# A change to a kernel

A Trainium2 kernel in Tile for eight cores. Each change is traced through the code before it is run; then its result is given, and at the end why.

## The inputs

From the reference program:

~~~python
D_MODEL = 1024
BATCH = 1
SEQ = 1024
DEPTH = 1
N_META = 16
CHUNK = 128
PAD = CHUNK - N_META
HEAD_DIM = 64
SB_HEADS = 4
SB_W = SB_HEADS * HEAD_DIM
SSD_HEADS = 8
SSD_W = SSD_HEADS * HEAD_DIM
SSD_GROUPS = 2
SSD_STATE = 128
SSD_CONV = 4
SSD_CONV_DIM = SSD_W + 2 * SSD_GROUPS * SSD_STATE
HG_HEADS = 4
HG_DK = 64
HG_DV = 64
HG_W = HG_HEADS * HG_DV
D_MIX = SB_W + SSD_W + HG_W
D_FF = 4 * D_MODEL
EPS = 1e-6
TINY = 1e-30
IN_SIZES = (SB_W, SB_W, SB_W,
            SSD_W, SSD_W, SSD_GROUPS * SSD_STATE, SSD_GROUPS * SSD_STATE, SSD_HEADS,
            HG_HEADS * HG_DK, HG_HEADS * HG_DK, HG_W, HG_W)
D_IN = 3 * SB_W + 2 * SSD_W + 2 * SSD_GROUPS * SSD_STATE + SSD_HEADS + 2 * HG_HEADS * HG_DK + 2 * HG_W
kernel_name = 'hymba_sb_ssd_hgrn2_block'
_first_inputs = setup_float32
_narrow_inputs = setup_float32
~~~

The reference program's inputs, by name, type and shape, before any split over the cores:

~~~text
x: bfloat16 [1, 1024, 1024]
meta_tokens: bfloat16 [16, 1024]
hg_lb_logits: bfloat16 [1, 256]
norm_mix_w: bfloat16 [1, 1024]
w_in: bfloat16 [1, 1024, 3336]
sb_q_norm: bfloat16 [1, 64]
sb_k_norm: bfloat16 [1, 64]
sb_out_norm: bfloat16 [1, 4, 64]
ssd_conv_w: bfloat16 [1, 4, 1024]
ssd_conv_b: bfloat16 [1, 1024]
ssd_dt_bias: bfloat16 [1, 8]
ssd_A_log: bfloat16 [1, 8]
ssd_D: bfloat16 [1, 8]
ssd_norm_w: bfloat16 [1, 2, 256]
hg_out_norm: bfloat16 [1, 4, 64]
w_out: bfloat16 [1, 1024, 1024]
norm_mlp_w: bfloat16 [1, 1024]
w_up: bfloat16 [1, 1024, 4096]
w_down: bfloat16 [1, 4096, 1024]
~~~

## The kernel

This version passes the check below. Parts that the changes do not touch are left out, as marked.

~~~python
import ml_dtypes
import numpy as np
import concourse.bass as bass
from concourse import mybir
from concourse.replica_groups import get_cc_xor_peer_info
F32 = mybir.dt.float32
BF = mybir.dt.bfloat16
ACT = mybir.ActivationFunctionType
ALU = mybir.AluOpType
AX = mybir.AxisListType
GROUPS = [list(range(8))]
EPS = 1e-6
NEG = -1e30
NT = 147
OWN = 19
LOG_TINY = 69.07755278982137
NUP = 4
HG_LEVELS = [64, 32, 16, 8, 4, 2, 1]
LOG_EXP = "natural_log_exp_and_others"
# ... lines 20 to 57 left out
def _body(tc, ins, outs):
    nc = tc.nc
    out = outs[0]
    V, A, G, T, SY = nc.vector, nc.scalar, nc.gpsimd, nc.tensor, nc.sync
    with tc.sbuf_pool(name="sb", bufs=1) as sb, tc.psum_pool(name="ps", bufs=1) as pp:
# ... lines 63 to 66 left out
        S = maker(sb)
        pe = tc.sbuf_pool(name="early", bufs=1)
        SE = maker(pe.__enter__())
        def P(shape, dt=F32):
            return pp.tile(shape, dt, name="bank", tag="bank", bufs=5)
        def X(shape, dt=F32):
            return pp.tile(shape, dt, name="aux", tag="aux", bufs=3)
# ... lines 74 to 91 left out
        hgbuf = S([128, 3072], F32, "hgbuf")
# ... lines 93 to 97 left out
        A.dma_start(out=ht[:], in_=head_d[:, :])
        ident, blk, mean_ = ht[:, 0:128], ht[:, 128:256], ht[:, 256:384]
        A.preload_act_table_set(LOG_EXP)
        nw = SE([16, 128], BF, "nw")
        G.dma_start(out=nw[0:8, :], in_=ins["norm_mix_w"][0].rearrange("(t p) -> t p", p=128))
        G.dma_start(out=nw[8:16, :], in_=ins["norm_mlp_w"][0].rearrange("(t p) -> t p", p=128))
        x2 = SE([19, 1024], BF, "x2")
        G.dma_start(out=x2[0:16, :], in_=ins["meta_tokens"][:, :])
        small = SE([34, 128], BF, "small")
        G.dma_start(out=small[32:33, :].rearrange("o (a b) -> o a b", a=2), in_=ins["sb_q_norm"][:, :].unsqueeze(1).to_broadcast([1, 2, 64]))
        G.dma_start(out=small[33:34, :].rearrange("o (a b) -> o a b", a=2), in_=ins["sb_k_norm"][:, :].unsqueeze(1).to_broadcast([1, 2, 64]))
        G.dma_start(out=small[0:32, :], in_=ins["ssd_conv_w"][0].rearrange("j (t p) -> (j t) p", p=128))
        cb8 = SE([128, 128], BF, "cb8")
        V.memset(cb8[:], 0.0)
        G.dma_start(out=cb8[0:8, :], in_=ins["ssd_conv_b"][0].rearrange("(t p) -> t p", p=128))
        b8 = S([128, 24], BF, "b8")
        G.dma_start(out=b8[:, 0:8], in_=ins["ssd_dt_bias"][0:1, :].to_broadcast([128, 8]))
        G.dma_start(out=b8[:, 8:16], in_=ins["ssd_A_log"][0:1, :].to_broadcast([128, 8]))
        G.dma_start(out=b8[:, 16:24], in_=ins["ssd_D"][0:1, :].to_broadcast([128, 8]))
# ... lines 117 to 125 left out
        cc = S([128, 32], F32, "cc")
        def load_w(t, c0, n, ks):
            for k in ks:
                SY.dma_start(out=t[:, k, :], in_=w_in[0, k * 128 : (k + 1) * 128, c0 : c0 + n])
        tf = S([128, f32cat.shape[1]], F32, "tf")
        tab = S([128, cat.shape[1]], BF, "tab")
# ... lines 132 to 136 left out
        SY.dma_start(out=cc[:], in_=core_d[bass.ds(pid, 1), :].to_broadcast([128, 32]))
        triu, onesf = tf[:, 0:128], tf[:, 128:256]
        reset10 = tf[:, 256:336]
# ... lines 140 to 142 left out
        for k, v in parts.items():
            pos[k] = tab[:, o : o + v.shape[1]]
            o += v.shape[1]
# ... lines 146 to 149 left out
        nssd = S([128, 512], BF, "nssd")
        nhg = S([128, 256], BF, "nhg")
        wo = S([128, 8, 1024], BF, "wo")
        def load_up(tile, g):
            for k in range(0, 8, 2):
                SY.dma_start(out=tile[:, k : k + 2, :], in_=ins["w_up"][0, k * 128 : (k + 2) * 128, g * 512 : (g + 1) * 512].rearrange("(k p) n -> p k n", p=128))
        wup = {}
        for g in range(NUP):
            wup[g] = S([128, 8, 512], BF, "wup%d" % g)
        def load_later():
            for k in range(0, 8, 2):
# ... lines 161 to 167 stand in the diff
            A.activation(dst, src, ACT.Ln, bias=eps[0 : src.shape[0], :], scale=scale)
            A.activation(dst, dst, ACT.Exp, scale=-0.5)
        diag = SE([128, 8, 4, 128], BF, "diag")
        zt = diag[:, 0].rearrange("p a b -> p (a b)")
        V.memset(zt, 0.0)
        def warm(n):
            pz_ = P([128, 512])
            for _ in range(n):
                T.matmul(pz_[:], lhsT=zt[:, 0:128], rhs=zt, start=True, stop=True)
        warm(8)
        dtr = S([128, 16], F32, "dtr")
# ... lines 179 to 193 stand in the diff
        V.tensor_copy(out=nwc[:], in_=pt[:])
        pxo = [X([128, 4, 128], BF) for _ in range(2)]
        for k in range(8):
            T.transpose(pxo[k // 4][:, k % 4, :], xo[:, k * 128 : (k + 1) * 128], ident)
        pxm = X([128, 8, 19])
        for k in range(8):
            T.matmul(pxm[:, k, :], lhsT=x2[:, k * 128 : (k + 1) * 128], rhs=sel[:], start=True, stop=True, skip_group_check=True)
        warm(2)
        orow = S([128, 1024], BF, "orow")
        msr = S([128, 2], F32, "msr")
        V.memset(msr[:], 1.0)
        V.scalar_tensor_tensor(out=orow[:], in0=xo[:], scalar=1.0, in1=xo[:], op0=ALU.mult, op1=ALU.mult, accum_out=msr[:, 0:1])
# ... lines 206 to 208 left out
        V.tensor_tensor(out=ym[:], in0=pxm[:], in1=nwc[:, 0:8].unsqueeze(2).to_broadcast([128, 8, 19]), op=ALU.mult)
        V.scalar_tensor_tensor(out=orow[0:19, :], in0=x2[:], scalar=1.0, in1=x2[:], op0=ALU.mult, op1=ALU.mult, accum_out=msr[0:19, 1:2])
        A.activation(xh[:, 0, OWN:NT], pxo[0][:, 0, :], ACT.Copy, scale=nwc[:, 0:1])
        A.activation(xh[:, 1, OWN:NT], pxo[0][:, 1, :], ACT.Copy, scale=nwc[:, 1:2])
        A.activation(xh[:, :, 0:OWN], ym[:], ACT.Copy)
        for k in range(2, 8):
            A.activation(xh[:, k, OWN:NT], pxo[k // 4][:, k % 4, :], ACT.Copy, scale=nwc[:, k : k + 1])
        mrh = S([128, 2], BF, "mrh")
        mrl = S([128, 2], BF, "mrl")
        rsqrt(msr[:], msr[:], 1.0 / 1024)
        for k in range(8):
            V.scalar_tensor_tensor(out=xl[:, k, OWN:NT], in0=pxo[k // 4][:, k % 4, :], scalar=nwc[:, k : k + 1], in1=xh[:, k, OWN:NT], op0=ALU.mult, op1=ALU.subtract)
            if k == 0:
                V.tensor_tensor(out=xl[:, :, 0:OWN], in0=ym[:], in1=xh[:, :, 0:OWN], op=ALU.subtract)
            if k == 3:
                V.tensor_copy(out=mrh[:], in_=msr[:])
                V.tensor_tensor(out=mrl[:], in0=msr[:], in1=mrh[:], op=ALU.subtract)
# ... lines 226 to 234 left out
        def proj_pass(ps, c0, lo_col, src, ts=(0, 1)):
            for t in ts:
                for k in range(8):
                    w = wqkv[:, k, c0 + t * 128 : c0 + (t + 1) * 128]
                    T.matmul(ps[:, t, :], lhsT=w, rhs=src[:, k, lo_col:NT], start=(k == 0 and t == 0 and src is xh), stop=(k == 7 and src is xl), skip_group_check=True)
        def scale_rows(ps, lo_col, name):
            n = NT - lo_col
            nrm = SE([128, 2, n], F32, "n" + name)
            V.tensor_tensor(out=nrm[:], in0=ps[:], in1=rbc[:, lo_col:NT].unsqueeze(1).to_broadcast([128, 2, n]), op=ALU.mult)
# ... lines 244 to 260 left out
        pt = P([128, 34], BF)
        T.transpose(pt[:], small[:], ident[0:34, 0:34])
        cols = S([128, 34], F32, "cols")
        V.tensor_copy(out=cols[:], in_=pt[:])
# ... lines 265 to 275 left out
        V.tensor_tensor(out=xn[:, :, 0:OWN], in0=ym[:], in1=rbc[:, 0:OWN].unsqueeze(1).to_broadcast([128, 8, OWN]), op=ALU.mult)
        rk = head_rsqrt(sqk, NT)
        proj_pass(pqr, 0, OWN, xl)
        V.scalar_tensor_tensor(out=nk[:], in0=nk[:], scalar=cols[:, 33:34], in1=rk, op0=ALU.mult, op1=ALU.mult)
        V.tensor_copy(out=mk[:, :, 0, :], in_=nk[:, :, OWN:NT])
        V.tensor_tensor(out=mk[:, :, 1, :], in0=nk[:, :, OWN:NT], in1=mk[:, :, 0, :], op=ALU.subtract)
        def row_proj(ps, w, c0, n, own=True):
# ... lines 283 to 289 left out
        every = S([128, 8, 768], BF, "every")
        with tc.collective(replica_groups=GROUPS, shared_outs=[every[:]], sems=2) as co:
            co.remote_dma_broadcast_einops(every[:, :, 0:512], mine[:, 0:512], remote_sem=co.sems[0], repeat="R p f -> S p R f")
# ... lines 293 to 297 left out
            co.remote_dma_broadcast_einops(every[:, :, 512:768], mine[:, 512:768], remote_sem=co.sems[1], repeat="R p f -> S p R f")
# ... lines 299 to 302 left out
            co.wait_inc(co.sems[0], 16, acquire=[every[:, :, 0:512]])
            co.wait_inc(co.sems[1], 16, acquire=[every[:, :, 512:768]])
# ... lines 305 to 307 left out
        V.tensor_scalar(out=qwc[:], in0=cols[:, 32:33], scalar1=0.125, scalar2=None, op0=ALU.mult)
        V.tensor_copy(out=km[:, :, 0, :], in_=nk[:, :, 0:16])
        V.tensor_tensor(out=km[:, :, 1, :], in0=nk[:, :, 0:16], in1=km[:, :, 0, :], op=ALU.subtract)
        rq = head_rsqrt(sqq, 128)
        V.scalar_tensor_tensor(out=nq[:], in0=nq[:], scalar=qwc[:], in1=rq, op0=ALU.mult, op1=ALU.mult)
        V.tensor_copy(out=qh[:], in_=nq[:])
        V.tensor_tensor(out=ql[:], in0=nq[:], in1=qh[:], op=ALU.subtract)
# ... lines 315 to 321 left out
        V.tensor_scalar(out=cb8[:], in0=cb8[:], scalar1=0.5, scalar2=None, op0=ALU.mult)
# ... lines 323 to 329 left out
        def d_step(k):
            st, sp_ = k == 0, k == 7
# ... lines 332 to 342 left out
        def z_pair(slots, out_aps, biases, n, diag_mask=False):
# ... lines 344 to 348 left out
            for si, kap in enumerate(slots):
                for hp in range(2):
                    for khl, qt in ((0, qh), (1, qh), (0, ql)):
                        for par, z in ((0, za), (1, zb)):
                            r0, r1 = par * 64, par * 64 + 64
                            first = khl == 0 and qt is qh and not diag_mask
                            T.matmul(z[:, si, hp, :], lhsT=kap[r0:r1, hp, khl, :], rhs=qt[r0:r1, hp, :], start=first, stop=(qt is ql), skip_group_check=diag_mask)
            for si in range(len(slots)):
                for par, z in ((0, za), (1, zb)):
                    kw = {} if biases[si] is None else dict(bias=biases[si])
                    A.activation(out_aps[si][:, par * 256 : par * 256 + 256].rearrange("p (a b) -> p a b", a=2), z[:, si], ACT.Softplus, **kw)
        ek = every[:, :, 0:512].rearrange("p r (a b c) -> p r a b c", a=2, b=2)
        def z_slots(s0, s1):
            z_pair([ek[:, s] for s in range(s0, s1)], [sp[:, s, :] for s in range(s0, s1)], [cc[:, 2 + s : 3 + s] for s in range(s0, s1)], 128)
# ... lines 363 to 367 left out
        V.tensor_tensor(out=dtr[:, 0:8], in0=pdt[:, 0:8], in1=b8[:, 0:8], op=ALU.add)
        V.tensor_tensor(out=dtr[0:16, 8:16], in0=pdm[0:16, :], in1=b8[0:16, 0:8], op=ALU.add)
# ... lines 370 to 372 left out
        A.activation(nl[:], pf[:], ACT.Softplus, scale=-1.0)
        graw = SE([128, 256], F32, "graw")
        V.tensor_copy(out=graw[:], in_=pg)
        vim = S([16, 256], BF, "vim")
        A.activation(vim[:], pim[0:16, :], ACT.Copy)
        dt, dtm = dt2[:, 0:8], dt2[0:16, 8:16]
        pa = S([128, 8], F32, "pa")
        V.tensor_tensor(out=pa[:], in0=dt, in1=aneg[:], op=ALU.mult)
        pam = S([16, 8], F32, "pam")
        V.tensor_tensor(out=pam[:], in0=dtm, in1=aneg[0:16, :], op=ALU.mult)
        nah = S([128, 8], BF, "nah")
        V.tensor_scalar(out=nah[:], in0=pa[:], scalar1=-1.0, scalar2=None, op0=ALU.mult)
        nal = S([128, 8], BF, "nal")
        V.scalar_tensor_tensor(out=nal[:], in0=pa[:], scalar=-1.0, in1=nah[:], op0=ALU.mult, op1=ALU.subtract)
        vi = S([128, 256], BF, "vi")
        V.tensor_copy(out=vi[:], in_=pi)
        qraw = SE([128, 2, 128], F32, "qraw")
        V.tensor_copy(out=qraw[:], in_=pq[:])
        spf = S([128, 2, NT], F32, "spf")
        V.tensor_tensor(out=spf[:], in0=pf[:], in1=nl[:], op=ALU.add)
        kg = S([128, 2, NT], BF, "kg")
        G.tensor_scalar(out=nsb[:], in0=nsb[:], scalar1=-1.0, scalar2=None, op0=ALU.mult)
        G.tensor_scalar(out=nssd[:], in0=nssd[:], scalar1=0.5, scalar2=None, op0=ALU.mult)
        G.tensor_scalar(out=nhg[:], in0=nhg[:], scalar1=0.25, scalar2=None, op0=ALU.mult)
        make_diag(G, (3,))
        qg = S([128, 2, 2, 128], BF, "qg")
        G.memset(qg[:], 0.0)
        dec = [S([128, 4, 128], F32, "dec%d" % g) for g in range(2)]
        def decay_matrix(g):
            sgm = X([128, 4, 128])
            T.matmul(sgm[:], lhsT=ident, rhs=neg.unsqueeze(1).to_broadcast([128, 4, 128]), start=True, stop=False, skip_group_check=True)
            for j in range(4):
                h = g * 4 + j
# ... lines 406 to 419 stand in the diff
        T.matmul(pc[0:16, 24:32], lhsT=onesf[0:16, 0:16], rhs=pam[:], start=True, stop=True)
        cn = S([128, 2, 128], F32, "cn")
        V.tensor_scalar(out=nl[:], in0=nl[:], scalar1=LOG_TINY, scalar2=None, op0=ALU.min)
        for t in range(2):
            V.tensor_tensor_scan(out=cn[:, t, :], data0=onesf, data1=nl[:, t, OWN:NT], initial=0.0, op0=ALU.mult, op1=ALU.add)
        cm = S([128, 2, 16], F32, "cm")
        for t in range(2):
            V.tensor_tensor_scan(out=cm[:, t, :], data0=onesf[:, 0:16], data1=nl[:, t, 0:16], initial=0.0, op0=ALU.mult, op1=ALU.add)
        acs = S([128, 16], F32, "acs")
        V.tensor_copy(out=acs[:], in_=pc[:, 0:16])
        acm = S([16, 16], F32, "acm")
        V.tensor_copy(out=acm[:], in_=pc[0:16, 16:32])
        wend = S([128, 8], F32, "wend")
        V.tensor_tensor(out=wend[:], in0=acs[:, 0:8], in1=acs[:, 8:16], op=ALU.subtract)
        wendm = S([16, 8], F32, "wendm")
        V.tensor_tensor(out=wendm[:], in0=acm[:, 0:8], in1=acm[:, 8:16], op=ALU.subtract)
# ... lines 436 to 443 stand in the diff
        for n, b in enumerate(HG_LEVELS):
            cv = cnf.rearrange("p (m c) -> p m c", c=2 * b)
            dv = dl[:, n, :].rearrange("p (m c) -> p m c", c=2 * b)
            nb = 256 // (2 * b)
            mid = cv[:, :, b - 1 : b].to_broadcast([128, nb, b])
# ... lines 449 to 454 stand in the diff
        ee = SE([128, 2, 144], BF, "ee")
        A.activation(ee[:], de[:], ACT.Exp, scale=-1.0)
# ... lines 457 to 462 stand in the diff
        sg = S([128, 256], F32, "sg")
        A.activation(sg[:], graw[:], ACT.Tanh, scale=0.5)
        ea = S([128, 8], F32, "ea")
        A.activation(ea[:], acs[:, 0:8], ACT.Exp, scale=-1.0)
        ggs, ws = {}, {}
        order = [7, 6, 5, 4, 3, 2, 1, 0, 8]
        abf = abuf[:].bitcast(F32)
        def gexp(n):
            s = order[n]
            np_ = 16 if s == 8 else 128
            ggs[n] = abf[0:np_, (n % 4) * 512 : (n % 4 + 1) * 512]
            A.activation(ggs[n], spm[0:16, :] if s == 8 else sp[:, s, :], ACT.Exp, scale=-1.0)
        sz = S([128, 512], F32, "sz")
        groups = ((0, 3), (3, 6), (6, 8))
        pu = [P([128, t1 - t0, NT]) for t0, t1 in groups]
        for k in range(8):
# ... lines 479 to 486 stand in the diff
        G.tensor_scalar(out=sg[:], in0=sg[:], scalar1=1.0, scalar2=None, op0=ALU.add)
        G.tensor_tensor(out=sg[:], in0=sg[:], in1=graw[:], op=ALU.mult)
        G.tensor_tensor(out=sg[:], in0=sg[:], in1=nhg[:], op=ALU.mult)
        ke = SE([128, 2, 144], BF, "ke")
        V.tensor_tensor(out=ke[:, :, 0:128], in0=ee[:, :, 0:128], in1=kg[:, :, OWN:NT], op=ALU.mult)
        V.tensor_tensor(out=ke[:, :, 128:144], in0=ee[:, :, 128:144], in1=kg[:, :, 0:16], op=ALU.mult)
        xbc = S([128, 8, NT], BF, "xbc")
        def conv_mm(t0, t1):
            ps = P([128, t1 - t0, NT])
            for t in range(t0, t1):
                T.matmul(ps[:, t - t0, :], lhsT=cb8[:], rhs=ident[:, t : t + 1].to_broadcast([128, NT]), start=True, stop=False)
                for j in range(4):
                    T.matmul(ps[:, t - t0, :], lhsT=diag[:, t, j, :], rhs=u[:, t, j : j + NT], start=False, stop=(j == 3))
# ... lines 500 to 505 stand in the diff
        kq = abuf[:, 6144:7936].rearrange("p (a b) -> p a b", a=7)
        ko = abuf[:, 7936:8192]
        V.tensor_copy(out=ko.rearrange("p (a b) -> p a b", a=2), in_=kg[:, :, OWN:NT])
        qo = qs[:].rearrange("p a b -> p (a b)")
        def kq_level(n):
            b = HG_LEVELS[n]
            ev = el[:, n, :].rearrange("p (m c) -> p m c", c=2 * b)
            ov = kq[:, n, :].rearrange("p (m c) -> p m c", c=2 * b)
            kv = ko.rearrange("p (m c) -> p m c", c=2 * b)
            qv = qo.rearrange("p (m c) -> p m c", c=2 * b)
            V.tensor_tensor(out=ov[:, :, 0:b], in0=ev[:, :, 0:b], in1=kv[:, :, 0:b], op=ALU.mult)
            V.tensor_tensor(out=ov[:, :, b : 2 * b], in0=ev[:, :, b : 2 * b], in1=qv[:, :, b : 2 * b], op=ALU.mult)
        for par in range(2):
            r0, r1 = par * 64, par * 64 + 64
            G.tensor_tensor(out=qg[r0:r1, :, par, :], in0=el[r0:r1, 7, :].rearrange("p (a b) -> p a b", a=2), in1=qs[r0:r1], op=ALU.mult)
# ... lines 521 to 558 stand in the diff
            T.matmul(phs[r0 : r0 + 64, h // 2, :], lhsT=ker[:, h * 64 : (h + 1) * 64], rhs=vi[:, h * 64 : (h + 1) * 64], start=True, stop=True)
# ... lines 560 to 594 stand in the diff
        cb = graw[:].rearrange("p (a b) -> p a b", a=2)
        V.tensor_tensor(out=wendm[:], in0=wendm[:], in1=dtm, op=ALU.mult)
# ... lines 597 to 608 stand in the diff
            np_ = 16 if s == 8 else 128
            for par in range(2):
                c0 = par * 256
                src = spm[:, c0 : c0 + 256] if s == 8 else sp[:, s, c0 : c0 + 256]
                if n > 0:
                    T.matmul(suf[par][:], lhsT=upto, rhs=sp[:, order[n - 1], c0 : c0 + 256], start=False, stop=False, skip_group_check=True)
                T.matmul(suf[par][:], lhsT=later, rhs=src, start=(n == 0), stop=True, skip_group_check=True)
                j = (2 * n + par) % 4
                E_, w_ = eb[0:np_, 0, j, :], eb[0:np_, 1, j, :]
                A.activation(E_, suf[par][0:np_, :], ACT.Exp, scale=-1.0)
                ws[n, par] = w_
                V.scalar_tensor_tensor(out=w_, in0=ggs[n][:, c0 : c0 + 256], scalar=-1.0, in1=E_, op0=ALU.add, op1=ALU.mult)
        def attend(n):
            s = order[n]
            vsrc = vm[:] if s == 8 else (mine[:, 512:768] if s == 7 else ev_[:, s, :])
            for par in range(2):
                for hp in range(2):
                    h = hp * 2 + par
                    T.matmul(osb[:, h, :], lhsT=ws[n, par][:, hp * 128 : (hp + 1) * 128], rhs=vsrc[:, h * 64 : (h + 1) * 64], start=(n == 0 and h == 0), stop=(n == 8 and h == 3), skip_group_check=True)
        sc = hgbuf[:, 1024:1280].bitcast(BF).rearrange("p (a b) -> p a b", a=4)
        sd = hgbuf[:, 1920:2048].rearrange("p (a b) -> p a b", a=4)
        def hg_levels(par):
            r0, r1 = par * 64, par * 64 + 64
            pd = P([128, 2, 6, 32])
            for hp in range(2):
                for n in range(6):
                    for m in range(4):
                        c0 = hp * 128 + m * 32
                        lt = kq[r0:r1, n + 2, c0 : c0 + 32] if n < 5 else ko[r0:r1, c0 : c0 + 32]
                        rt = kq[r0:r1, n + 2, c0 : c0 + 32] if n < 5 else qo[r0:r1, c0 : c0 + 32]
                        T.matmul(pd[m * 32 : m * 32 + 32, hp, n, :], lhsT=lt, rhs=rt, start=True, stop=True, skip_group_check=True, tile_position=(r0, m * 32))
            po = P([128, 2, 128])
            for hp in range(2):
                c0 = hp * 128
                T.matmul(po[0:64, hp, 64:128], lhsT=kq[r0:r1, 0, c0 : c0 + 64], rhs=kq[r0:r1, 0, c0 + 64 : c0 + 128], start=True, stop=True, skip_group_check=True, tile_position=(r0, 0))
                for m in range(2):
                    c1 = c0 + m * 64
                    T.matmul(po[m * 64 : m * 64 + 32, hp, m * 64 + 32 : m * 64 + 64], lhsT=kq[r0:r1, 1, c1 : c1 + 32], rhs=kq[r0:r1, 1, c1 + 32 : c1 + 64], start=True, stop=True, skip_group_check=True, tile_position=(r0, m * 64))
            md = hgbuf[:, 1536:1920].rearrange("p (h n t) -> p h n t", h=2, n=6)
            for hp in range(2):
                V.tensor_tensor(out=md[:, hp], in0=pd[:, hp], in1=hgm, op=ALU.mult)
            A.activation(sc[0:64, par::2, 64:128], po[0:64, :, 64:128], ACT.Copy)
# ... lines 651 to 710 stand in the diff
        for g in range(NUP, 8):
            wup[g] = SW([128, 8, 512], BF, "wup%d" % g)
        pm = tc.sbuf_pool(name="mix", bufs=1, reuse_waits="tile")
        es_m = pm.__enter__()
# ... lines 715 to 755 stand in the diff
            V.tensor_tensor(out=yt[:, c], in0=yt[:, c], in1=ydz[:, c], op=ALU.add)
# ... lines 757 to 792 stand in the diff
            V.scalar_tensor_tensor(out=orow[:, h * 64 : (h + 1) * 64], in0=osb[:, h, :], scalar=hss[:, 4 + h : 5 + h], in1=nsb[:, h * 64 : (h + 1) * 64], op0=ALU.mult, op1=ALU.mult)
        pm.__exit__(None, None, None)
        pl = tc.sbuf_pool(name="late", bufs=1, reuse_waits="tile")
        es_l = pl.__enter__()
        SL = maker(es_l)
# ... lines 798 to 801 left out
        ss = SL([128, 1], F32, "ss2")
        uT = sp[:].rearrange("p a (b c) -> p (a b) c", c=128)
        rls = [hgbuf[:, 2048 + j * 512 : 2560 + j * 512] for j in range(2)]
        wdn = [abuf[:, j * 4096 : (j + 1) * 4096].rearrange("p (k n) -> p k n", k=8) for j in range(2)]
        wdn += [SL([128, 8, 512], BF, "wdn%d" % j) for j in range(2)]
        def load_down(tile, f0, c0):
            for f in range(0, 8, 2):
                SY.dma_start(out=tile[:, f : f + 2, :], in_=ins["w_down"][0, (f0 + f) * 128 : (f0 + f + 2) * 128, c0 : c0 + 512].rearrange("(k p) n -> p k n", p=128))
        for j in range(4):
            load_down(wdn[j], j * 8, 0)
        ph = [X([128, 4, 128]) for _ in range(2)]
        for d in range(8):
            T.matmul(ph[d // 4][:, d % 4, :], lhsT=xo[:, d * 128 : (d + 1) * 128], rhs=ident, start=(d % 4 == 0), stop=False, skip_group_check=True)
        def w_out(k0, k1, last):
            for d in range(8):
                for k in range(k0, k1):
                    T.matmul(ph[d // 4][:, d % 4, :], lhsT=wo[:, k, d * 128 : (d + 1) * 128], rhs=oT[:, k, :], start=False, stop=(last and k == k1 - 1), skip_group_check=True)
                if last and d % 4 == 3:
                    for e in range(d - 3, d + 1):
                        if d == 7:
                            A.activation(hT[:, e, :], ph[e // 4][:, e % 4, :], ACT.Copy, scale=nwc[:, 8 + e : 9 + e])
# ... lines 823 to 829 left out
        def h_split():
            for c in range(2):
                A.activation(hhi[:, c * 4 : c * 4 + 4, :], ph[c][:], ACT.Copy)
                V.tensor_tensor(out=hlo[:, c * 4 : c * 4 + 4, :], in0=ph[c][:], in1=hhi[:, c * 4 : c * 4 + 4, :], op=ALU.subtract)
        def h_rows():
            for c in range(2):
                ps = P([128, 512])
                for d in range(4):
                    for src in (hhi, hlo):
# ... lines 839 to 846 stand in the diff
            T.matmul(ps, lhsT=uT[:, f, :], rhs=w[:, f % 8, o0 : o0 + n], start=(f == 0), stop=(f == 31))
        for g in range(8):
            ps = P([128, 4, 128])
            for f, k in [(f, k) for f in range(4) for k in range(8)] if g else [(f, k) for k in range(8) for f in range(4)]:
                T.matmul(ps[:, f, :], lhsT=wup[g][:, k, f * 128 : (f + 1) * 128], rhs=hT[:, k, :], start=(k == 0 and (g > 0 or f == 0)), stop=(k == 7), skip_group_check=(g == 0))
            rl = rls[g % 2]
            A.activation(rl, ps[:].rearrange("p a b -> p (a b)"), ACT.Relu)
            V.tensor_tensor(out=uT[:, g * 4 : g * 4 + 4, :].rearrange("p a b -> p (a b)"), in0=rl, in1=rl, op=ALU.mult)
            if g < 4:
                load_down(wup[g], g * 8, 512)
            if g == 0:
                h_split()
            if g == 2:
# ... lines 860 to 867 stand in the diff
                for f in range(32):
                    down(ps[:], f, c0, n)
                V.scalar_tensor_tensor(out=land[:, 0, :], in0=ps[:], scalar=ss[:], in1=h_[:, c0 : c0 + n], op0=ALU.mult, op1=ALU.add)
                for arm in tc.SwitchCoreId([mybir.EngineType.Pool], n=128):
# ... lines 872 to 874 left out
                    if r:
                        co.remote_dma(land[:, r, :], land[:, 0, :], remote_sem=sem, pid=to.peer_pid, routing_id=to.peer_routing_id, dma_engine_mask=to.peer_dma_mask)
                    else:
                        if c0 == 0:
                            co.wait_entry_barrier(synchronizes=[every[:, 1:2, 0:1]])
                        inc = sum(get_cc_xor_peer_info(base + o, o).peer_dma_mask.bit_count() for o in range(1, 8))
                        co.wait_inc(sem, inc, acquire=[land[:, 1:8, :]])
                SY.dma_start(out=out[0].rearrange("(r p) f -> p r f", p=128)[:, :, c0 : c0 + n], in_=land)
        pl.__exit__(None, None, None)
        pw.__exit__(None, None, None)
~~~

## The check

Each version is built for the chip and then run in the instruction-level simulator with its race detector on. The run must end, and the outputs must be finite and agree with the reference within bounds. A version can fail by a data race, a semaphore race, a deadlock, NaN or inf, wrong values, a read of memory that it has not written, or a refusal by the build. The simulator fills memory that was never written with NaN and refuses most reads of bytes that still belong to an earlier tile. Tile gives a tile its slot at its first write; tiles of one tag take their slots in the order in which the code first writes them, while other ready work may be reordered; a deadlock over slots is found when the kernel is built.

## Change 1, to the kernel above

~~~diff
--- before.py
+++ after.py
@@ -161,7 +161,8 @@
                 SY.dma_start(out=wz[:, k : k + 2, :], in_=w_in[0, k * 128 : (k + 2) * 128, 768:1280].rearrange("(k p) n -> p k n", p=128))
             for k in range(8):
                 SY.dma_start(out=wo[:, k, :], in_=ins["w_out"][0, k * 128 : (k + 1) * 128, :])
-            load_up(wup[0], 0)
+            for g in range(NUP):
+                load_up(wup[g], g)
         eps = S([128, 1], F32, "eps")
         V.memset(eps[:], EPS)
         def rsqrt(dst, src, scale):
@@ -179,15 +180,27 @@
         V.memset(dtr[:], 0.0)
         u = SE([128, 8, 150], BF, "u")
         G.memset(u[:, :, 0:3], 0.0)
-        mine2f = S([128, 336], F32, "mine2")
+        mine2f = S([128, 8, 42], F32, "mine2")
         mine2 = mine2f[:].bitcast(BF)
+        every2f = S([128, 9, 42], F32, "every2")
+        every2 = every2f[:].bitcast(BF)
+        mine3f = S([128, 8, 42], F32, "mine3")
+        mine3 = mine3f[:].bitcast(BF)
+        every3f = S([128, 8, 42], F32, "every3")
+        every3 = every3f[:].bitcast(BF)
+        land2 = S([128, 8, 256], BF, "land2")
+        first = S([128, 8], F32, "first")
+        mhalf = S([128, 4], F32, "mhalf")
+        G.memset(mhalf[:], -0.5)
+        G.memset(first[:], 0.0)
+        G.memset(first[:, 0:1], 1.0)
+        G.memset(every2f[:, 0, :], 0.0)
         spm = S([128, 512], BF, "spm")
         G.memset(spm[:], 0.0)
         rowsm = SE([128, 768], BF, "rowsm")
         G.memset(rowsm[:], 0.0)
         xwm = SE([128, 512], BF, "xwm")
         G.memset(xwm[:], 0.0)
-        G.memset(mine2f[:, 256:272], 0.0)
         pt = P([128, 16], BF)
         T.transpose(pt[:], nw[:], ident[0:16, 0:16])
         nwc = S([128, 16], F32, "nwc")
@@ -406,14 +419,13 @@
                 for n_ in (nah, nal):
                     T.matmul(sgm[:, j, :], lhsT=n_[:, h : h + 1].to_broadcast([128, 128]), rhs=upto, start=False, stop=(n_ is nal and j == 3), skip_group_check=True)
             return sgm
-        def decay_exp(g, sgm, j):
-            A.activation(dec[g][:, j, :], sgm[:, j, :], ACT.Exp, bias=acs[:, g * 4 + j : g * 4 + j + 1])
+        def decay_exp(g):
+            A.activation(dec[g][:], dec[g][:], ACT.Exp)
         pc = X([128, 32])
         z_slots(0, 2)
         sg0 = decay_matrix(0)
         z_slots(2, 4)
         sg1 = decay_matrix(1)
-        tot_out = mine2f[:, 256:266]
         T.matmul(pc[:, 0:8], lhsT=triu, rhs=pa[:], start=True, stop=True)
         T.matmul(pc[:, 8:16], lhsT=onesf, rhs=pa[:], start=True, stop=True)
         T.matmul(pc[0:16, 16:24], lhsT=triu[0:16, 0:16], rhs=pam[:], start=True, stop=True)
@@ -436,8 +448,8 @@
         de = SE([128, 2, 144], F32, "de")
         V.tensor_tensor(out=de[:, :, 0:128], in0=cn[:, :, 127:128].to_broadcast([128, 2, 128]), in1=cn[:], op=ALU.subtract)
         V.tensor_tensor(out=de[:, :, 128:144], in0=cm[:, :, 15:16].to_broadcast([128, 2, 16]), in1=cm[:], op=ALU.subtract)
-        G.tensor_copy(out=tot_out[:, 0:8], in_=acs[:, 8:16])
-        G.tensor_copy(out=tot_out[:, 8:10], in_=cn[:, :, 127])
+        G.tensor_copy(out=mine2f[:, :, 40], in_=acs[:, 8:16])
+        G.tensor_copy(out=mine2f[:, :, 41].rearrange("p (a q) -> p a q", a=2), in_=cn[:, :, 127:128].to_broadcast([128, 2, 4]))
         dl = hgbuf[:, 0:2048].rearrange("p (a b) -> p a b", a=8)
         el = hgbuf[:, 2048:3072].bitcast(BF).rearrange("p (a b) -> p a b", a=8)
         cnf = cn[:].rearrange("p a b -> p (a b)")
@@ -449,6 +461,8 @@
             V.tensor_tensor(out=dv[:, :, 0:b], in0=mid, in1=cv[:, :, 0:b], op=ALU.subtract)
             V.tensor_tensor(out=dv[:, :, b : 2 * b], in0=cv[:, :, b : 2 * b], in1=mid, op=ALU.subtract)
         V.tensor_copy(out=dl[:, 7, :], in_=cnf)
+        for g, sgm in enumerate((sg0, sg1)):
+            V.tensor_tensor(out=dec[g][:], in0=sgm[:], in1=acs[:, g * 4 : g * 4 + 4].unsqueeze(2).to_broadcast([128, 4, 128]), op=ALU.add)
         z_slots(4, 6)
         z_slots(6, 7)
         A.preload_act_table_set(EXP_TANH)
@@ -457,6 +471,7 @@
         A.activation(kg[:], spf[:], ACT.Exp, scale=-1.0)
         A.activation(wend[:], wend[:], ACT.Exp)
         A.activation(wendm[:], wendm[:], ACT.Exp)
+        A.activation(mine2f[:, :, 40:42], mine2f[:, :, 40:42], ACT.Exp, scale=-1.0)
         tq = SE([128, 2, 128], BF, "tq")[:]
         A.activation(tq, qraw[:], ACT.Tanh, scale=0.5)
         A.activation(el, dl, ACT.Exp, scale=-1.0)
@@ -479,8 +494,7 @@
             for (t0, t1), ps in zip(groups, pu):
                 for t in range(t0, t1):
                     T.matmul(ps[:, t - t0, :], lhsT=wx[:, k, t * 128 : (t + 1) * 128], rhs=xn[:, k, :], start=(k == 0 and t == t0), stop=(k == 7), skip_group_check=True)
-        for j in range(4):
-            decay_exp(0, sg0, j)
+        decay_exp(0)
         for (t0, t1), ps in zip(groups, pu):
             V.tensor_copy(out=u[:, t0:t1, 3:150], in_=ps[:])
         G.memset(hgbuf[:, 1024:1280], 0.0)
@@ -500,6 +514,7 @@
             return ps
         def conv_act(ps, t0, t1):
             A.activation(th[:, t0:t1, :], ps[:], ACT.Tanh)
+        def conv_out(ps, t0, t1):
             V.scalar_tensor_tensor(out=xbc[:, t0:t1, :], in0=th[:, t0:t1, :], scalar=1.0, in1=ps[:], op0=ALU.add, op1=ALU.mult)
         qs = S([128, 2, 128], BF, "qs")
         V.scalar_tensor_tensor(out=qs[:], in0=tq, scalar=1.0, in1=qraw[:], op0=ALU.add, op1=ALU.mult)
@@ -521,38 +536,34 @@
         kq_level(6)
         pc0 = conv_mm(0, 3)
         conv_act(pc0, 0, 3)
+        pc1 = conv_mm(3, 6)
+        conv_out(pc0, 0, 3)
+        conv_act(pc1, 3, 6)
         kq_level(5)
-        decay_exp(1, sg1, 0)
-        pc1 = conv_mm(3, 6)
-        conv_act(pc1, 3, 6)
-        decay_exp(1, sg1, 1)
         pc2 = conv_mm(6, 8)
+        conv_out(pc1, 3, 6)
+        conv_act(pc2, 6, 8)
         ptr = P([128, 6, 128], BF)
         pke = P([128, 4, 128], BF)
+        for t in range(3):
+            T.transpose(ptr[:, t, :], xbc[:, t, OWN:NT], ident)
         for t in range(2):
             T.transpose(pke[:, t, :], ke[:, t, 0:128], ident)
         for t in range(2):
             T.transpose(pke[0:16, 2 + t, :], ke[:, t, 128:144], ident)
+        for t in range(3, 6):
+            T.transpose(ptr[:, t, :], xbc[:, t, OWN:NT], ident)
         pz = P([128, 512])
         def z_step(k):
             T.matmul(pz[:], lhsT=xn[:, k, OWN:NT], rhs=wz[:, k, :], start=(k == 0), stop=(k == 7))
-        z_step(0)
-        z_step(1)
-        for t in range(3):
-            T.transpose(ptr[:, t, :], xbc[:, t, OWN:NT], ident)
-        conv_act(pc2, 6, 8)
-        kq_level(4)
-        kq_level(3)
-        decay_exp(1, sg1, 2)
-        decay_exp(1, sg1, 3)
         ker = SE([128, 256], BF, "ker")
         A.activation(ker[:], pke[:, 0:2, :].rearrange("p a b -> p (a b)"), ACT.Copy)
         kerm = SE([16, 256], BF, "kerm")
         A.activation(kerm[:], pke[0:16, 2:4, :].rearrange("p a b -> p (a b)"), ACT.Copy)
-        z_step(2)
-        z_step(3)
-        for t in range(3, 6):
-            T.transpose(ptr[:, t, :], xbc[:, t, OWN:NT], ident)
+        z_step(0)
+        rows = S([128, 768], BF, "rows")
+        V.tensor_copy(out=rows[:], in_=ptr[:].rearrange("p a b -> p (a b)"))
+        z_step(1)
         phs = P([128, 4, 64])
         for h in range(4):
             r0 = (h % 2) * 64
@@ -560,35 +571,37 @@
         for h in range(4):
             r0 = (h % 2) * 64
             T.matmul(phs[r0 : r0 + 64, 2 + h // 2, :], lhsT=kerm[:, h * 64 : (h + 1) * 64], rhs=vim[:, h * 64 : (h + 1) * 64], start=True, stop=True)
-        rows = S([128, 768], BF, "rows")
-        V.tensor_copy(out=rows[:], in_=ptr[:].rearrange("p a b -> p (a b)"))
-        A.activation(mine2[:, 544:672].rearrange("p (a b) -> p a b", a=2), phs[:, 0:2, :], ACT.Copy)
+        A.activation(mine2[:, :, 64:80], phs[:, 0:2, :].rearrange("p a (q f) -> p (a q) f", f=16), ACT.Copy)
         hsm = S([128, 2, 64], F32, "hsm")
         A.activation(hsm[:], phs[:, 2:4, :], ACT.Copy)
         def hb(ap, n):
             return ap.unsqueeze(2).to_broadcast([n, 8, 64])
         def h3(ap):
             return ap.rearrange("p (h d) -> p h d", h=8)
-        for k in range(4, 8):
-            z_step(k)
         wdt = S([128, 8], F32, "wdt")
         V.tensor_tensor(out=wdt[:], in0=wend[:], in1=dt, op=ALU.mult)
         xwd = SE([128, 512], BF, "xwd")
         V.tensor_tensor(out=h3(xwd[:]), in0=h3(rows[:, 0:512]), in1=hb(wdt[:], 128), op=ALU.mult)
-        pst = P([128, 512])
+        z_step(2)
+        z_step(3)
+        pst = X([128, 512])
         for g in range(2):
             T.matmul(pst[:, g * 256 : (g + 1) * 256], lhsT=rows[:, 512 + g * 128 : 640 + g * 128], rhs=xwd[:, g * 256 : (g + 1) * 256], start=True, stop=True)
+        conv_out(pc2, 6, 8)
+        V.tensor_copy(out=mine2[:, :, 0:64], in_=pst[:].rearrange("p (h d) -> p h d", h=8))
+        kq_level(4)
+        kq_level(3)
+        for k in range(4, 8):
+            z_step(k)
         gexp(0)
+        decay_exp(1)
         A.activation(sz[:], pz[:], ACT.Tanh, scale=0.5)
-        A.preload_act_table_set(LOG_EXP)
-        V.tensor_copy(out=mine2[:, 0:512], in_=pst[:])
         ptm = P([128, 6, 128], BF)
         for t in range(6):
             T.transpose(ptm[:, t, :], xbc[:, t, 0:128], ident)
         xdt = S([128, 512], BF, "xdt")
         G.tensor_tensor(out=h3(xdt[:]), in0=h3(rows[:, 0:512]), in1=hb(dt, 128), op=ALU.mult)
         xD = S([128, 512], BF, "xD")
-        G.tensor_tensor(out=h3(xD[:]), in0=h3(rows[:, 0:512]), in1=hb(b8[:, 16:24], 128), op=ALU.mult)
         pcb = P([128, 2, 128])
         for g in range(2):
             T.matmul(pcb[:, g, :], lhsT=xbc[:, 4 + g, OWN:NT], rhs=xbc[:, 6 + g, OWN:NT], start=True, stop=True)
@@ -597,12 +610,9 @@
         for n in range(3):
             kq_level(n)
         V.scalar_tensor_tensor(out=sz[:], in0=sz[:], scalar=1.0, in1=pz[:], op0=ALU.add, op1=ALU.mult)
-        V.tensor_copy(out=wup[1][0:1, 0, 0:1], in_=mine2[0:1, 0:1])
-        for g in range(1, NUP):
-            load_up(wup[g], g)
-        osb = X([128, 4, 64])
         ev_ = every[:, :, 512:768]
         suf = [X([128, 256]) for _ in range(2)]
+        osb = X([128, 4, 64])
         eb = abuf[:, 4096:6144].rearrange("p (a b c) -> p a b c", a=2, b=4)
         def suffix(n):
             s = order[n]
@@ -651,60 +661,64 @@
             for m in range(2):
                 A.activation(sc[m * 64 : m * 64 + 32, par::2, m * 64 + 32 : m * 64 + 64], po[m * 64 : m * 64 + 32, :, m * 64 + 32 : m * 64 + 64], ACT.Copy)
             V.tensor_reduce(out=sd[:, par::2, :], in_=md.rearrange("p h n t -> p h t n"), op=ALU.add, axis=AX.X)
-        every2f = S([128, 8, 336], F32, "every2")
-        every2 = every2f[:].bitcast(BF)
-        with tc.collective(replica_groups=GROUPS, shared_outs=[every2f[:]], sems=1) as co:
-            (recv,) = co.sems
-            co.remote_dma_broadcast_einops(every2f[:], mine2f[:], remote_sem=recv, repeat="R p f -> S p R f")
+        Mt = hgbuf[:, 2048:2560].bitcast(BF).rearrange("p (a b) -> p a b", a=8)
+        ydz = hgbuf[:, 0:512]
+        sze = hgbuf[:, 512:1024]
+        yt = hgbuf[:, 1024:1536]
+        stm = S([128, 512], BF, "stm")
+        def decay_cb(g):
+            G.tensor_tensor(out=Mt[:, g * 4 : g * 4 + 4, :], in0=cb[:, g : g + 1, :].to_broadcast([128, 4, 128]), in1=dec[g][:], op=ALU.mult)
+        def prefix():
+            for run, c0, c1, w in ((run64, 0, 64, 40), (run16, 64, 80, 41)):
+                for c in range(8):
+                    st = every2[:, c, c0:c1]
+                    if c < 2:
+                        V.tensor_copy(out=run[:, c, :], in_=st)
+                    else:
+                        V.scalar_tensor_tensor(out=run[:, c, :], in0=run[:, c - 1, :], scalar=every2f[:, c, w : w + 1], in1=st, op0=ALU.mult, op1=ALU.add)
+                V.tensor_copy(out=mine3[:, :, c0:c1], in_=run)
+            for w in (40, 41):
+                V.tensor_tensor_scan(out=mine3f[:, :, w], data0=every2f[:, 0:8, w], data1=first[:], initial=0.0, op0=ALU.mult, op1=ALU.add)
+        def meta_state():
+            psm = P([128, 512])
+            for g in range(2):
+                T.matmul(psm[:, g * 256 : (g + 1) * 256], lhsT=rowsm[:, 512 + g * 128 : 640 + g * 128], rhs=xwm[:, g * 256 : (g + 1) * 256], start=True, stop=True)
+            A.activation(stm[:], psm[:], ACT.Copy)
+        run64 = hgbuf[:, 2560:3072].rearrange("p (a b) -> p a b", a=8)
+        run16 = hgbuf[:, 1280:1408].rearrange("p (a b) -> p a b", a=8)
+        stmw = S([128, 512], BF, "stmw")
+        hsmw = S([128, 2, 64], BF, "hsmw")
+        with tc.collective(replica_groups=GROUPS, shared_outs=[every2f[:], every3f[:]], sems=2) as co:
+            co.remote_dma_broadcast_einops(every2f[:, 1:9, :], mine2f[:], remote_sem=co.sems[0], rearrange="R p S f -> S p R f")
             suffix(0)
             A.activation(cb, pcb[:], ACT.Copy)
             gexp(1)
-            Mt = hgbuf[:, 2048:2560].bitcast(BF).rearrange("p (a b) -> p a b", a=8)
-            for g in range(2):
-                G.tensor_tensor(out=Mt[:, g * 4 : g * 4 + 4, :], in0=cb[:, g : g + 1, :].to_broadcast([128, 4, 128]), in1=dec[g][:], op=ALU.mult)
-            ydz = hgbuf[:, 0:512]
-            sze = hgbuf[:, 512:1024]
-            yt = hgbuf[:, 1024:1536]
+            decay_cb(0)
+            hg_levels(0)
+            A.activation(rowsm[0:16, :], ptm[0:16].rearrange("p a b -> p (a b)"), ACT.Copy)
+            gexp(2)
+            suffix(1)
+            attend(0)
+            co.wait_inc(co.sems[0], 16, acquire=[every2f[:, 1:9, :]])
+            prefix()
+            decay_cb(1)
+            co.remote_dma_broadcast_einops(every3f[:], mine3f[:], remote_sem=co.sems[1], rearrange="R p S f -> S p R f")
+            hg_levels(1)
+            gexp(3)
+            suffix(2)
+            G.tensor_tensor(out=h3(xwm[0:16, :]), in0=h3(rowsm[0:16, 0:512]), in1=hb(wendm[:], 16), op=ALU.mult)
+            attend(1)
+            gexp(4)
+            suffix(3)
+            G.tensor_tensor(out=h3(xD[:]), in0=h3(rows[:, 0:512]), in1=hb(b8[:, 16:24], 128), op=ALU.mult)
+            for m in range(4):
+                G.tensor_copy(out=sc[m * 32 : m * 32 + 32, :, m * 32 : m * 32 + 32], in_=sd[m * 32 : m * 32 + 32])
+            attend(2)
+            meta_state()
+            gexp(5)
+            suffix(4)
             G.tensor_tensor(out=h3(sze), in0=h3(sz[:]), in1=hb(ea[:], 128), op=ALU.mult)
-            co.wait_inc(recv, 16, acquire=[every2f[:]])
-        hg_levels(0)
-        gexp(2)
-        suffix(1)
-        attend(0)
-        hg_levels(1)
-        gexp(3)
-        suffix(2)
-        A.activation(rowsm[0:16, :], ptm[0:16].rearrange("p a b -> p (a b)"), ACT.Copy)
-        G.tensor_tensor(out=h3(xwm[0:16, :]), in0=h3(rowsm[0:16, 0:512]), in1=hb(wendm[:], 16), op=ALU.mult)
-        attend(1)
-        gexp(4)
-        tm = hgbuf[:, 1280:1360].rearrange("p (a b) -> p a b", a=10)
-        V.tensor_tensor(out=tm, in0=every2f[:, :, 256:266].rearrange("p i h -> p h i"), in1=cc[:, 10:18].unsqueeze(1).to_broadcast([128, 10, 8]), op=ALU.mult)
-        pre = hgbuf[:, 1360:1440].rearrange("p (a b) -> p a b", a=10)
-        V.tensor_tensor_scan(out=pre.rearrange("p a b -> p (a b)"), data0=reset10, data1=tm.rearrange("p a b -> p (a b)"), initial=0.0, op0=ALU.mult, op1=ALU.add)
-        lw = hgbuf[:, 1440:1520].rearrange("p (a b) -> p a b", a=10)
-        V.tensor_tensor(out=lw, in0=pre, in1=pre[:, :, 7:8].to_broadcast([128, 10, 8]), op=ALU.subtract)
-        V.tensor_tensor(out=lw, in0=lw, in1=cc[:, 2:10].unsqueeze(1).to_broadcast([128, 10, 8]), op=ALU.add)
-        W_ = hgbuf[:, 2944:3024].rearrange("p (a b) -> p a b", a=10)
-        wm = hgbuf[:, 3024:3034]
-        def weigh(eng, s):
-            src, wt = (stm[:], wm[:, 0:8].unsqueeze(2)) if s == 7 else (every2[:, s, 0:512], W_[:, 0:8, s : s + 1])
-            eng.tensor_tensor(out=h3(sw[:, s, :]), in0=h3(src), in1=wt.to_broadcast([128, 8, 64]), op=ALU.mult)
-        psm = P([128, 512])
-        stm = S([128, 512], BF, "stm")
-        def meta_state():
-            for g in range(2):
-                T.matmul(psm[:, g * 256 : (g + 1) * 256], lhsT=rowsm[:, 512 + g * 128 : 640 + g * 128], rhs=xwm[:, g * 256 : (g + 1) * 256], start=True, stop=True)
-            A.activation(stm[:], psm[:], ACT.Copy)
-        suffix(3)
-        A.activation(W_, lw, ACT.Exp)
-        A.activation(wm, pre[:, :, 7], ACT.Exp, scale=-1.0)
-        for m in range(4):
-            G.tensor_copy(out=sc[m * 32 : m * 32 + 32, :, m * 32 : m * 32 + 32], in_=sd[m * 32 : m * 32 + 32])
-        gexp(5)
-        attend(2)
-        suffix(4)
-        meta_state()
+            co.wait_inc(co.sems[1], 16, acquire=[every3f[:]])
         pe.__exit__(None, None, None)
         pw = tc.sbuf_pool(name="wup", bufs=1, reuse_waits="tile")
         SW = maker(pw.__enter__())
@@ -715,41 +729,33 @@
         SM = maker(es_m)
         for g in range(NUP, 8):
             load_up(wup[g], g)
-        sw = SM([128, 8, 512], BF, "sw")
-        shw = SM([128, 8, 2, 64], BF, "shw")
-        for s in range(3, 7):
-            weigh(G, s)
-        G.tensor_tensor(out=shw[:, 7], in0=hsm[:], in1=wm[:, 8:10].unsqueeze(2).to_broadcast([128, 2, 64]), op=ALU.mult)
-        G.tensor_tensor(out=shw[:, 0:7], in0=every2[:, 0:7, 544:672].rearrange("p s (a b) -> p s a b", a=2), in1=W_[:, 8:10, 0:7].rearrange("p h s -> p s h").unsqueeze(3).to_broadcast([128, 7, 2, 64]), op=ALU.mult)
-        gexp(6)
-        weigh(V, 0)
-        attend(3)
-        suffix(5)
-        gexp(7)
-        weigh(V, 1)
-        attend(4)
+        G.tensor_tensor(out=h3(stmw[:]), in0=h3(stm[:]), in1=hb(every3f[:, :, 40], 128), op=ALU.mult)
+        G.tensor_tensor(out=hsmw[:], in0=hsm[:], in1=every3f[:, 0::4, 41:42].to_broadcast([128, 2, 64]), op=ALU.mult)
         pyd = P([128, 512])
         T.matmul(pyd[:], lhsT=ident, rhs=xD[:], start=True, stop=False, skip_group_check=True)
         for h in range(8):
             T.matmul(pyd[:, h * 64 : (h + 1) * 64], lhsT=Mt[:, h, :], rhs=xdt[:, h * 64 : (h + 1) * 64], start=False, stop=(h == 7), skip_group_check=True)
+        attend(3)
+        gexp(6)
+        suffix(5)
         V.tensor_tensor(out=ydz, in0=pyd[:], in1=sz[:], op=ALU.mult)
         ohg = P([128, 4, 64])
         for h in range(4):
             T.matmul(ohg[:, h, :], lhsT=sc[:, h, :], rhs=vi[:, h * 64 : (h + 1) * 64], start=(h == 0), stop=False, skip_group_check=True)
+        attend(4)
+        gexp(7)
         suffix(6)
-        gexp(8)
-        weigh(V, 2)
-        weigh(V, 7)
-        attend(5)
         sss = SM([128, 2], F32, "sss")
+        hss = SM([128, 8], F32, "hss")
+        hsq = SM([128, 8, 64], F32, "hsq")
         pyo = [None, None]
+        def rsqrt_small(ap):
+            G.tensor_scalar(out=ap, in0=ap, scalar1=EPS, scalar2=None, op0=ALU.add)
+            G.tensor_tensor(out=ap, in0=ap, in1=mhalf[:, 0 : ap.shape[1]], op=ALU.pow)
         def cross_mm(g):
             pyo[g] = P([128, 256])
-            for s in range(8):
-                T.matmul(pyo[g][:], lhsT=xbc[:, 6 + g, OWN:NT], rhs=sw[:, s, g * 256 : (g + 1) * 256], start=(s == 0), stop=(s == 7))
-        def cross_post(g):
-            cross_v(g)
-            cross_a(g)
+            T.matmul(pyo[g][:], lhsT=xbc[:, 6 + g, OWN:NT], rhs=every3[:, 4 * g : 4 * g + 4, 0:64], start=True, stop=False)
+            T.matmul(pyo[g][:], lhsT=xbc[:, 6 + g, OWN:NT], rhs=stmw[:, g * 256 : (g + 1) * 256], start=False, stop=True)
         def cross_v(g):
             c = slice(g * 256, (g + 1) * 256)
             V.tensor_tensor(out=yt[:, c], in0=pyo[g][:], in1=sze[:, c], op=ALU.mult)
@@ -757,36 +763,40 @@
         def cross_a(g):
             c = slice(g * 256, (g + 1) * 256)
             ysq = SM([128, 256], BF, "ysq%d" % g)
-            A.activation(ysq[:], yt[:, c], ACT.Square, accum_out=sss[:, g : g + 1])
-        suffix(7)
-        cross_mm(0)
-        attend(6)
-        cross_mm(1)
-        cross_post(0)
-        cross_v(1)
-        suffix(8)
-        cross_a(1)
-        for h in range(4):
-            for s in range(8):
-                T.matmul(ohg[:, h, :], lhsT=qg[:, h // 2, h % 2, :], rhs=shw[:, s, h // 2, :], start=False, stop=(h == 3 and s == 7), skip_group_check=True)
-        attend(7)
-        rsqrt(sss[:], sss[:], 0.25 / 256)
-        attend(8)
-        hsq = SM([128, 8, 64], F32, "hsq")
-        A.activation(hsq[:, 0:4, :], ohg[:], ACT.Square, scale=0.5)
-        A.activation(hsq[:, 4:8, :], osb[:], ACT.Square)
-        for g in range(2):
-            V.scalar_tensor_tensor(out=orow[:, 256 + g * 256 : 512 + g * 256], in0=yt[:, g * 256 : (g + 1) * 256], scalar=sss[:, g : g + 1], in1=nssd[:, g * 256 : (g + 1) * 256], op0=ALU.mult, op1=ALU.mult)
+            A.activation(ysq[:], yt[:, c], ACT.Square, scale=1.0 / 32, accum_out=sss[:, g : g + 1])
         oT = hgbuf[:, 1536:2048].bitcast(BF).rearrange("p (a b) -> p a b", a=8)
         def o_transpose(k0, k1):
             pt = P([128, k1 - k0, 128], BF)
             for k in range(k0, k1):
                 T.transpose(pt[:, k - k0, :], orow[:, k * 128 : (k + 1) * 128], ident)
-            A.activation(oT[:, k0:k1, :], pt[:], ACT.Copy)
-        hss = SM([128, 8], F32, "hss")
+            V.tensor_copy(out=oT[:, k0:k1, :], in_=pt[:])
+        for h in range(4):
+            for s in range(2):
+                rhs = hsmw[:, h // 2, :] if s else every3[:, h // 2 * 4 : h // 2 * 4 + 4, 64:80]
+                T.matmul(ohg[:, h, :], lhsT=qg[:, h // 2, h % 2, :], rhs=rhs, start=False, stop=(h == 3 and s == 1), skip_group_check=True)
+        cross_mm(0)
+        cross_mm(1)
+        attend(5)
+        gexp(8)
+        suffix(7)
+        cross_v(0)
+        cross_v(1)
+        cross_a(0)
+        cross_a(1)
+        attend(6)
+        suffix(8)
+        rsqrt_small(sss[:])
+        A.activation(hsq[:, 0:4, :], ohg[:], ACT.Square, scale=1.0 / 16)
+        V.tensor_reduce(out=hss[:, 0:4], in_=hsq[:, 0:4, :], op=ALU.add, axis=AX.X)
+        rsqrt_small(hss[:, 0:4])
+        for g in range(2):
+            V.scalar_tensor_tensor(out=orow[:, 256 + g * 256 : 512 + g * 256], in0=yt[:, g * 256 : (g + 1) * 256], scalar=sss[:, g : g + 1], in1=nssd[:, g * 256 : (g + 1) * 256], op0=ALU.mult, op1=ALU.mult)
+        attend(7)
+        attend(8)
         o_transpose(2, 6)
-        V.tensor_reduce(out=hss[:], in_=hsq[:], op=ALU.add, axis=AX.X)
-        rsqrt(hss[:], hss[:], 1.0 / 64)
+        A.activation(hsq[:, 4:8, :], osb[:], ACT.Square, scale=0.125)
+        V.tensor_reduce(out=hss[:, 4:8], in_=hsq[:, 4:8, :], op=ALU.add, axis=AX.X)
+        rsqrt_small(hss[:, 4:8])
         for h in range(4):
             V.scalar_tensor_tensor(out=orow[:, 768 + h * 64 : 832 + h * 64], in0=ohg[:, h, :], scalar=hss[:, h : h + 1], in1=sg[:, h * 64 : (h + 1) * 64], op0=ALU.mult, op1=ALU.mult)
         for h in range(4):
@@ -839,8 +849,8 @@
                         T.matmul(ps[:, d * 128 : (d + 1) * 128], lhsT=src[:, c * 4 + d, :], rhs=ident, start=(src is hhi and d == 0), stop=(src is hlo), skip_group_check=True)
                 V.tensor_copy(out=h_[:, c * 512 : (c + 1) * 512], in_=ps[:])
             A.activation(hlo[:].rearrange("p a b -> p (a b)"), h_[:], ACT.Square, accum_out=ss[:])
-            A.activation(ss[:], ss[:], ACT.Ln, bias=eps[:], scale=1.0 / 1024)
-            A.activation(ss[:], ss[:], ACT.Exp, scale=-1.0)
+            V.tensor_scalar(out=ss[:], in0=ss[:], scalar1=1.0 / 1024, scalar2=EPS, op0=ALU.mult, op1=ALU.add)
+            V.reciprocal(out=ss[:], in_=ss[:])
         def down(ps, f, c0, n):
             w = wdn[f // 8] if c0 == 0 else wup[f // 8]
             o0 = c0 % 512
@@ -860,8 +870,8 @@
                 h_rows()
         pieces = [(0, 512), (512, 256), (768, 256)]
         def landing(c0, n):
-            return every[:, :, c0 : c0 + n] if c0 < 768 else every2[:, :, c0 - 768 : c0 - 768 + n]
-        with tc.collective(replica_groups=GROUPS, shared_outs=[every[:], every2f[:]], sems=len(pieces)) as co:
+            return every[:, :, c0 : c0 + n] if c0 < 768 else land2[:, :, c0 - 768 : c0 - 768 + n]
+        with tc.collective(replica_groups=GROUPS, shared_outs=[every[:], land2[:]], sems=len(pieces)) as co:
             for (c0, n), sem in zip(pieces, co.sems):
                 land = landing(c0, n)
                 ps = P([128, n])
~~~

### Trace

1. Hunks in order.
 - h1: `load_later` loads all four `wup[g]` tiles.
 - h2: `mine2f` becomes [128,8,42]. New are `every2f` [128,9,42], `mine3f`, `every3f`, `land2`, `first`, `mhalf` and memsets; one `mine2f` memset goes.
 - h3, h6: the decay add moves to VectorE into `dec[g]`, with one in-place Exp per group.
 - h4, h5, h7: totals go to columns 40 and 41 of `mine2f`, then Exp.
 - h8: one `decay_exp(0)` replaces four.
 - h9–h11: `conv_act` is split; `pst` moves from tag bank to aux; `LOG_EXP` preload goes.
 - h12: the fence copy into `wup[1]` goes; `osb` is created after `suf`.
 - h13: one collective with two exchanges and `prefix()` between.
 - h14–h15: `sw`, `shw`, `weigh` go; cross matmuls read `every3`; `rsqrt_small` is new.
 - h16–h17: Ln/Exp become `reciprocal`; the last landing piece is `land2`.

2. Bytes of `mine2f`. One slot is 42 fp32 = 84 bf16. bf16 0:64 comes from `V.tensor_copy(out=mine2[:, :, 0:64], in_=pst...)`, 64:80 from the `phs` copy, and fp32 40 and 41 (bf16 80:84) from the two `G.tensor_copy` lines. All 84 are written for all eight slots, so losing the memset leaves no hole. In `phs`, `p a (q f) -> p (a q) f` has strides 64 and 16, which merge to eight steps of 16. Slot S therefore holds pair a = S//4, and column 41 repeats `cn[:, a, 127]` in that order.

3. Does the first exchange give the right slots? `"R p S f -> S p R f"` delivers slot S of core R to core S at R, in `every2f[:, 1:9, :]`. So slot c holds core c-1, and slot 0 is zeroed by `G.memset(every2f[:, 0, :], 0.0)`. Core S then handles SSD head S and one 16-column part of the HGRN state. Eight heads fit eight cores. The definition of the `rearrange=` form is not printed.

4. `prefix()` by hand.
 - c=0: run = 0. c=1: run = state of core 0.
 - c=2: run[1]·decay(core 1)+state(core 1).
 - c=7: includes cores 0 to 6.
 So `mine3[:, c]` is the state before core c, in the slot sent to core c. The weight scan uses `data0=every2f[:, 0:8, w]` and `first` = 1,0,...: out[0] = 0·0+1 = 1, out[1] = decay(core 0), out[7] = product of cores 0 to 6, as the meta state needs. Decay sign: `ea` is exp(-acs), and the totals also go through `scale=-1.0`, so the factors agree. Very large totals give 0, not inf. `mine3f` gets 0:64, 64:80, 40 and 41: complete.

5. Semaphores. The first send adds to `co.sems[0]`, the second to `co.sems[1]`; each wait is for 16, the constant already used for a broadcast from eight cores. The two exchanges share no semaphore, so increments of one cannot meet the other's wait. The second send reads `mine3f`, written by `prefix`, which reads `every2f` acquired by the first wait. No core's first send depends on a later receipt, so no cycle among cores is visible. `every3f` is in `shared_outs` of the same collective, and nothing local touches it before its acquire.

6. `hgbuf` overlaps. `Mt` (2048:2560) and `run64` (2560:3072, 8×64) cover `el`. The last readers, `kq_level(0..2)` and the `qg` product at level 7, precede in code. `run16` (1280:1408, 8×16) lies in `yt`, outside `sc` (1024:1280) and `md` (1536:1920). `yt` over `sc` is written by `cross_v` after the `ohg` matmuls that read `sc`. Same-tile hazards are ordered by Tile.

7. Aux tag, three slots. The order is sg0, sg1, pc, then pst, suf0, suf1, osb. sg0 and sg1 end at the new VectorE adds and pc at the copies to `acs`, `acm`. `pst` ends at the `mine2` copy, before `attend(0)` first writes `osb`. Creating `osb` later alters nothing in first-write order. Does `dec` need `acs` while pc waits for a slot? pc is the third of three, so no cycle.

8. Bank tag, five slots. pc0 ends at `conv_out(pc0, 0, 3)`, pc1 at its `conv_out`. Then pc2, ptr, pke, pz, phs are exactly five; phs needs only ker, kerm, vi and vim, and ker and kerm need pke. The delayed `conv_out(pc2, 6, 8)` needs no further bank. ptm and pcb follow as ptr, pke, pc2 and phs end. In `hg_levels(0)` ptm, pcb, pd, po are live, with pz ending at the `sz` product. Later ohg, pyo0, pyo1 and pt fit, pyd having ended. No cycle.

9. Rings. `eb` has four entries, two per n: suffix(n+2) must follow attend(n). suffix(2) follows attend(0), suffix(5) follows attend(3), suffix(8) follows attend(6). `ggs` has four: gexp(4) follows suffix(0), gexp(8) follows suffix(4); gexp(8) precedes suffix(8). Sound.

10. `dec`: the add gives `sgm+acs`, then Exp, the same value as Exp with that bias; masked entries near -1e30 go to 0. VectorE takes one PSUM input there, as the Trainium skill's PSUM page allows.

11. Norms. SSD: (1/32)² = 0.25/256. HGRN: (1/16)² = 0.25/64. Stick-breaking: 0.125² = 1/64. EPS is added, then power -0.5; `mhalf` is written by memset with four columns, and the calls use two or four. GpSimd operands `sss`, `hss` are SBUF. Whether GpSimd takes `pow` in `tensor_tensor` the Trainium skill does not say. `ss` becomes 1/(ss/1024+EPS), equal to Exp(-Ln).

12. Table sets: is Ln used after the removed `LOG_EXP` preload? Both `rsqrt` calls and the Ln in `h_rows` are replaced; Exp, Tanh, Square, Copy and Relu remain among printed lines. The Trainium skill's ScalarE page describes cheap functions as filler in each set.

13. Cross reads. `every3[:, 4*g:4*g+4, 0:64]` is 256 columns for pyo; `every3[:, ..., 64:80]` is 4×16 = 64 for ohg. `stmw` weighs by `every3f[:, :, 40]`, `hsmw` by slots 0 and 4 of column 41, one per pair. All follow the second wait. `rowsm`, `xwm` and `stm` are finished before `pe.__exit__`, and `stm`, `stmw` are persistent.

14. `land2`: the piece (768,256) maps to 0:256 of a [128,8,256] tile; slot 0 is written locally, 1:8 acquired. Space: `every2f` shrinks from 10752 bytes to 1512, against 1344+1344+4096+1280+48 added; the total falls, and the mix pool loses 10240. The removed `wup[1]` write only delayed loads.

15. Nothing traced fails. The riskiest access is the second send and read of `every3`, closed by `co.wait_inc(co.sems[1], 16, acquire=[every3f[:]])`. What remains is the acceptance of `pow` on GpSimd and of the `rearrange=` send, neither contradicted by a printed line. A pass is forecast.

Verdict before the run: it passes the check (chance of passing: 78 in 100).

### Result

The version read memory that it had not written, or went out of bounds.

~~~text
concourse.bass_interp.WorkerFailure: Worker process crashed during simulation: 7 (exit code 1)
Worker 7 raised RuntimeError: Attempt to read data for sbuf tensor land2_184 (id: 37) accessed memory that's partially uninitialized
~~~

## Trying a fix

Worker 7 read bytes of `land2` that nothing had written. `SY.dma_start(..., in_=land)` stands after the arms and runs on every core over all eight slots. Locally only `land[:, 0, :]` is written. The branch `if r:` sends slot 0 away; only its `else` announces arrivals, and `inc` counts senders `base + o` with offset `o`. So likely, lines 872 to 874 being left out, only the group's base core receives slots 1:8. Elsewhere `every` and the old `every2f` already held earlier broadcast data. The change's `land2` has no such write, so on worker 7 its piece at column 768 reads 1:8 bare. A repair must initialise those slots on all cores before the collective. One early memset does that and leaves the output DMA alone; `every` keeps its broadcasts, so needs nothing.

~~~diff
--- before.py
+++ after.py
@@ -193,4 +193,5 @@
         mhalf = S([128, 4], F32, "mhalf")
         G.memset(mhalf[:], -0.5)
+        G.memset(land2[:, 1:8, :], 0.0)
         G.memset(first[:], 0.0)
         G.memset(first[:, 0:1], 1.0)
~~~

The memset covers exactly the slots that no local instruction writes, so every byte of `land` is defined on all cores. It precedes the collective that lists `land2[:]` in `shared_outs`, whose entry should order it before arriving writes; a race there is the new risk. No tile or byte is added. The failing read stood at the last piece, so earlier stages ran on that worker, but a race or a wrong value could still have been hidden. Chance of passing: 85 in 100.

The patched version passed the check.

The run confirms that writing slots 1 to 7 of `land2` beforehand is enough, and reports no race of the memset with the arriving data; the patched version was not run on a chip. The memset only quiets the check: on the receiving core arriving data replace the zeros, and on the others the output DMA copies zeros in place of unwritten bytes, so no result changes. It gives up no part of the change. The try says that a repair "must" initialise the slots; keeping the other ranks from reading them would be another way, not tried here. Which core receives is inferred, because lines 872 to 874 are left out, as the try's "likely" says. No other printed place needs mending.

## Why change 1 failed

Every byte of an SBUF tile that a `dma_start` reads must have been written on the core that reads it. A count announced in the receiver's arm fills nothing on the cores that only send, while a DMA placed after the arms runs on all of them. The join of the arms pads the count on those cores up to the largest, so the DMA is released there although no data has come. Before the change each landing buffer had been filled by `remote_dma_broadcast_einops` on every core. What the other ranks copied out of its slots 1 to 7 was old exchange data, which held no result either, so the check objects to the unwritten read and not to a value.

On a chip. Only the checker objects to this; by the code and the pages no harm to the result on a chip follows (not run).

The trace in hindsight. The forecast failed at step 14: "slot 0 is written locally, 1:8 acquired". Slot 0 is written on every core, but slots 1 to 7 are filled on the receiving rank alone. The step assumed that an acquire in one arm means data on every core, and did not ask who writes slots 1 to 7 on a core that takes `if r:`.

Comparing the old target with the new would also have shown it: the second hunk zeroes `every2f[:, 0, :]` and other tiles, but not `land2`.

Step 15 consequently named `every3` as the riskiest access, though that buffer is filled on every core. The two acceptances that it left open, `pow` on GpSimd and the `rearrange=` send, are settled by the pass of the patched version, which uses both. The space numbers of step 14 recount correctly: 9240 bytes saved against 8112 added.

Step 1 miscounts its labels: the diff has sixteen hunks, not seventeen, and from the fifth on the labels run one too high. The collective with two exchanges is in the twelfth hunk, the landing in `land2` in the sixteenth.

To carry over. When a gather's landing buffer is moved from a reused tile to a fresh one, check on a non-receiving rank who writes each slot that code after the core-id switch reads; a wait in the receiver's arm fills nothing on the others.
